# Two-layer transformer encoder with adaptive norms, mixed token mixers, gated feed-forward

A Trainium2 kernel in Tile, and a series of changes to it. Each change is traced through the code, then its result is given.

The kernel runs two encoder layers over 256 tokens held as two 128-row tiles, each layer being norm, mixers, output projection and a gated feed-forward of 5632 channels. Weights are loaded by DMA and either used exactly or split into a high and a low part, and TensorE sums most products in six `acc` banks while two `ms` banks take transposes, small sums and the `V` and `E` sums of `by_blocks`. Python queues interleave the work: `pending` holds the closing steps of a group until `flush`, `background` and `late["then"]` hold deferred steps, and `pump` draws modulation steps from the generator `mods` at the rate of the current phase. In the first layer's first four up-projection groups the shift for rows from 1024 on is missing from the products, and per-channel sums in `late["sums"]` add it afterwards. Dependencies follow the order in which the code issues its accesses, with manual order edges placed where the scheduler should prefer one ready instruction over another.

## The inputs

The reference program's inputs, by name, type and shape:

~~~text
x: float32 [1, 256, 2048]
c: float32 [1, 2048]
w_mod: float32 [2, 2048, 12288]
b_mod: float32 [2, 12288]
w_in: float32 [2, 2048, 4288]
gmlp_ln_g: float32 [2, 512]
gmlp_ln_b: float32 [2, 512]
gmlp_w_s: float32 [2, 4, 128, 128]
gmlp_b_s: float32 [2, 4, 128]
mla_q_norm: float32 [2, 384]
mla_w_uq: float32 [2, 384, 768]
mla_kv_norm: float32 [2, 256]
mla_w_ukv: float32 [2, 256, 1024]
sconv_w: float32 [2, 3, 512]
conf_w_dw: float32 [2, 31, 512]
conf_b_dw: float32 [2, 512]
conf_ln_g: float32 [2, 512]
conf_ln_b: float32 [2, 512]
w_out: float32 [2, 2048, 2048]
post_mix_g: float32 [2, 2048]
post_mix_b: float32 [2, 2048]
ffn_w_up: float32 [2, 2048, 11264]
ffn_w_conv: float32 [2, 3, 5632]
ffn_b_conv: float32 [2, 5632]
ffn_w_down: float32 [2, 5632, 2048]
post_ffn_g: float32 [2, 2048]
post_ffn_b: float32 [2, 2048]
~~~

## The kernel

This version passes the check below. Parts that the changes do not touch are left out, as marked.

~~~python
from contextlib import ExitStack
import concourse.bass as bass
import concourse.tile as tile
from concourse import mybir
from concourse._compat import with_exitstack
F32 = mybir.dt.float32
F32R = mybir.dt.float32r
AF = mybir.ActivationFunctionType
ALU = mybir.AluOpType
AX = mybir.AxisListType
P = 128
D = 2048
S = 256
DEPTH = 2
W_G = 512
KT = D // P
D_FF = 5632
NF = D_FF // P
Q_LORA = 384
KV_LORA = 256
HEADS = 4
IN_COLS = 4288
C_UV, C_Q, C_SB, C_SC, C_AG = 0, 1024, 1728, 2240, 3264
ALPHA = (2.0 * DEPTH) ** 0.25
LN_EPS = 1e-5
RMS_EPS = 1e-6
ATT_SCALE = 192.0 ** -0.5
NEG = -1e30
SHIFT_M, SCALE_M, GATE_M, SHIFT_F, SCALE_F, GATE_F = range(6)
RATES = [
    dict(B=1.3, attend=1.3, C=1.9, out=1.0, out_next=0.0, out_last=0.0, up_first=0.5, up_late=0.75, up_renewed=0.25, up=0.75, down=0.8, down_next=0.7, down_last=0.0),
    dict(D=1.0, U=0.0, V=0.0, B=0.0, C=0.0, E=1.1, attend=0.0, out=0.85, out_next=0.9, out_last=0.0, up_first=0.3, up_late=0.3, up_renewed=0.3, up=0.3, down=0.7, down_next=0.7, down_last=0.0),
]
STEPS = [
    dict(B=1, C=6, out=2, up=2),
    dict(U=6, B=(1, 4, 5, 5, 5, 5, 5, 5), C=4, E=8, out=0, up=2),
]
PLAIN_UNITS = 2
LATE = 8
MODS_AHEAD = 3
BATCHES = ((0, 4), (4, 4), (8, 4), (12, 4))
FEED_US, BLOCK_US, LEAD_US = 2.7, 0.432, 6.0
UQ_ORDER = [h * 192 + c for h in range(4) for c in range(128)] + [h * 192 + 128 + c for h in range(4) for c in range(64)]
PARAMS = 16 + 2 * (96 + 153 + 176)
class Packed:
    def __init__(self, nc, name, size):
        self.flat = nc.dram_tensor(f"in_{name}_dram", (size,), F32, kind="ExternalInput").ap()
        self.size, self.at, self.plan = size, 0, []
    def take(self, width, cut):
        at = self.at
        self.at += P * width
        assert self.at <= self.size
        self.plan.append((at, width, cut))
        return self.flat[at : at + P * width].rearrange("(p c) -> p c", p=P)
    def array(self, a):
        import numpy as np
        assert self.at == self.size == a.size
        flat = np.empty(self.size, np.float32)
        for at, width, cut in self.plan:
            flat[at : at + P * width] = cut(a).reshape(-1)
        return flat
def rows_of(l, k0, nk, c0, width):
    return lambda a: a[l, k0 * P : (k0 + nk) * P, c0 : c0 + width].reshape(nk, P, width).transpose(1, 0, 2)
@with_exitstack
def encoder_kernel(ctx: ExitStack, tc: tile.TileContext, A: dict, consts: bass.AP, out: bass.AP):
    nc = tc.nc
    pe, act, dve, pool = nc.tensor, nc.scalar, nc.vector, nc.gpsimd
    keep = ctx.enter_context(tc.tile_pool(name="keep", bufs=1))
    rawp = ctx.enter_context(tc.tile_pool(name="rawp", bufs=4))
    splitp = ctx.enter_context(tc.tile_pool(name="splitp", bufs=4))
    tmpp = ctx.enter_context(tc.tile_pool(name="tmpp", bufs=4))
    actp = ctx.enter_context(tc.tile_pool(name="actp", bufs=10))
    slotp = ctx.enter_context(tc.tile_pool(name="slotp", bufs=11))
    smallp = ctx.enter_context(tc.tile_pool(name="smallp", bufs=2))
    accp = ctx.enter_context(tc.tile_pool(name="accp", bufs=6, space=bass.MemoryType.PSUM))
    gatep = ctx.enter_context(tc.tile_pool(name="gatep", bufs=2))
    dramp = ctx.enter_context(tc.tile_pool(name="dramp", bufs=4, space=bass.MemoryType.DRAM))
    msp = ctx.enter_context(tc.tile_pool(name="msp", bufs=2, space=bass.MemoryType.PSUM))
    def raw_tile(name):
        return rawp.tile([P, 2048], F32, tag="raw", name=name)
    def tmp_tile(name):
        return tmpp.tile([P, 512], F32, tag="tmp", name=name)
    def ms_tile(name):
        return msp.tile([P, 512], F32, tag="ms", name=name)
    def acc_tile(name):
        return accp.tile([P, 512], F32, tag="acc", name=name)
    def mm(o, lhsT, rhs, start, stop):
        pe.matmul(o, lhsT, rhs, start=start, stop=stop, skip_group_check=True)
    def ident_act(o, i, scale, bias):
        return act.activation(out=o, in_=i, func=AF.Identity, scale=scale, bias=bias)
    def slot(name, dtype=F32):
        return slotp.tile([P, 1024], dtype, tag="slot", name=name)
    cst = keep.tile([P, 1024], F32, name="cst")
    nc.sync.dma_start(out=cst[:, 0:128], in_=consts[:, 0:128])
    ident = cst[:, 0:128]
    rot = cst[:, 128:256]
    idup = cst[0:64, 256:384]
# ... lines 98 to 100 left out
    ones_r = keep.tile([P, P], F32R, name="ones")
    ones = ones_r.bitcast(F32)
    pool.memset(ones, 1.0)
    mhalf = keep.tile([P, 4], F32, name="mhalf")
    pool.memset(mhalf, -0.5)
    rms_eps = keep.tile([P, 2], F32, name="rms_eps")
    pool.memset(rms_eps[:, 0:1], RMS_EPS / ATT_SCALE**2)
    pool.memset(rms_eps[:, 1:2], RMS_EPS)
    def power(o, i):
        return pool.tensor_tensor(out=o, in0=i, in1=mhalf[:, : i.shape[1]], op=ALU.pow)
    X = []
    for t in range(2):
        x_t = keep.tile([P, D], F32, name=f"x{t}")
        X.append(x_t)
    par = keep.tile([P, -(-PARAMS // 16) * 16], F32, name="par")
# ... lines 116 to 120 left out
    crep = keep.tile([P, D], F32, name="crep")
    for i in range(4):
        ps = acc_tile("ps_c")
        mm(ps, ones[0:1, :], crow[0:1, i * 512 : (i + 1) * 512], True, True)
        act.activation(out=crep[:, i * 512 : (i + 1) * 512], in_=ps, func=AF.Silu)
    at = [16 + l * 425 for l in range(DEPTH)]
    bcol = [par[:, at[l] : at[l] + 96] for l in range(DEPTH)]
    PM = [par[:, at[l] + 96 : at[l] + 249] for l in range(DEPTH)]
    PF = [par[:, at[l] + 249 : at[l] + 425] for l in range(DEPTH)]
    def plus_one(l, *ms):
        for m in ms:
            b = bcol[l][:, m * KT : (m + 1) * KT]
            dve.tensor_scalar(out=b, in0=b, scalar1=1.0, scalar2=None, op0=ALU.add)
    plus_one(0, SCALE_M)
    def rest_of_constants():
        nc.sync.dma_start(out=par[:, 112:PARAMS], in_=A["params"][:, 112:PARAMS])
        nc.sync.dma_start(out=cst[:, 128:1024], in_=consts[:, 128:1024])
        plus_one(0, SCALE_F, GATE_M, GATE_F)
        plus_one(1, SCALE_M, SCALE_F, GATE_M, GATE_F)
    MOD = {}
    last_step = [None]
    data_dep = mybir.DependencyInfo(mybir.DependencyClass.Sync, mybir.DependencyReason.DATA)
    order_dep = mybir.DependencyInfo(mybir.DependencyClass.NoSync, mybir.DependencyReason.DATA)
    def mod_block(l, m, kt, col):
        raw = raw_tile("wmod")
# ... lines 146 to 152 left out
    GATE = {}
    closed = []
    GATES = [(l, m) for l in range(DEPTH) for m in (GATE_M, GATE_F)]
    chores = []
    def chore():
        if chores and chores[0]():
            chores.pop(0)
    def mod_stream(order):
        for entry in order:
            yield from entry() if callable(entry) else column_steps(*entry)
        while chores:
            yield
            chore()
    columns = {}
    def column_steps(l, m, k0=0, k1=KT):
        if k0 == 0:
            columns[(l, m)] = [keep.tile([P, KT], F32, name=f"{n}_{l}_{m}") for n in ("sums", "mod")]
# ... lines 170 to 184 left out
    late = {"sums": keep.tile([P, 16], F32, name="late"), "then": [], "tasks": []}
    def late_row(cols):
        line = dramp.tile([P, KT - LATE], F32, name="line_late")
        pool.dma_start(out=line, in_=cols)
        late["row"] = gatep.tile([P, D], F32, tag="gate", name="late_row")[:, : (KT - LATE) * P]
# ... lines 190 to 206 left out
    def gate_rows(l, m, cols):
        line = dramp.tile([KT, P], F32, name=f"line_{l}_{m}")
        def turn():
            if pace["phase"].startswith("up"):
                return False
            ps = ms_tile("ps_gate")
            pe.transpose(ps[0:KT, 0:P], cols, ident)
            rows = keep.tile([KT, P], F32, tag="rows", name=f"rows_{l}_{m}")
            act.copy(rows, ps[0:KT, 0:P])
            nc.scalar.dma_start(out=line, in_=rows)
            return True
        def spread():
            if GATES.index((l, m)) > len(closed) + 1:
                return False
            g = gatep.tile([P, D], F32, tag="gate", name=f"gate_{l}_{m}")
# ... lines 222 to 231 left out
    def phase(l, name):
        pace["phase"] = name
        pace["rate"] = RATES[l][name]
    def pump():
        pace["credit"] += pace["rate"]
        while pace["credit"] >= 1.0:
            pace["credit"] -= 1.0
            next(mods, None)
# ... lines 240 to 252 left out
    def flush():
        while pending:
            pending.pop(0)()
    def drain_background():
        while background:
            background.pop(0)()
    def stream(load, products, bg=0):
        item = load()
        flush()
# ... lines 262 to 268 left out
    def held(i, kind):
        name, n = hold[kind]
        if n > 0:
            hold[kind][1] = n - 1
            tc.add_manual_dep(i.ins, name, order_dep, reason="the norm is what the next products wait for")
    exact_turn = [0]
    def weights(w, k0, nk, c0, width, exact=False, spare=0):
        w, l = w
        n = nk * width
        if exact:
            parts, per = [], min(nk, max(1, 1024 // width))
            for k in range(0, nk, per):
                if spare:
                    r = slot("wexact")
                else:
                    tag = ("whi", "wlo")[exact_turn[0] % 2]
                    exact_turn[0] += 1
                    r = splitp.tile([P, 1024], F32, tag=tag, name="wexact")
                m = per * width
                nc.sync.dma_start(out=r[:, :m], in_=w.take(m, rows_of(l, k0 + k, per, c0, width)))
                for j in range(per):
                    parts.append((r[:, j * width : (j + 1) * width], None))
            return parts
        raw = raw_tile("wraw")
        nc.sync.dma_start(out=raw[:, :n], in_=w.take(n, rows_of(l, k0, nk, c0, width)))
        per = max(1, 1024 // width)
        parts = []
        for k in range(0, nk, per):
            m = per * width
            if k < spare:
                hi, lo = slot("thi", F32R), slot("tlo", F32R)
            else:
                hi = splitp.tile([P, 1024], F32R, tag="whi", name="whi")
                lo = splitp.tile([P, 1024], F32R, tag="wlo", name="wlo")
            r = raw[:, k * width : k * width + m]
            held(act.copy(hi[:, :m], r), "cast")
            i = dve.tensor_tensor(out=lo[:, :m], in0=r, in1=hi[:, :m].bitcast(F32), op=ALU.subtract)
            held(i, "split")
            for j in range(per):
                parts.append((hi[:, j * width : (j + 1) * width], lo[:, j * width : (j + 1) * width]))
        return parts
    def act_pair(name):
        both = actp.tile([P, 4 * S], F32R, tag="act", name=name).rearrange("p (k h t) -> p k h t", k=2, h=2)
        return [both[:, :, 0, :], both[:, :, 1, :], both]
    hT = []
    def new_hT():
        hT[:] = [act_pair("hT") for _ in range(KT // 2)]
    last_cast = [None]
    def split(dst, src):
        hi, lo = dst[:2]
        last_cast[0] = act.copy(hi, src).ins.name
        dve.tensor_tensor(out=lo, in0=src, in1=hi.bitcast(F32), op=ALU.subtract)
    def group(w, c0, width, name, then, ntm=0, nk=2, hF=None, bg=0, spare=0):
        ncm = (width - 512 * ntm) // P
        box = {}
        def products(item, u):
            if u == 0:
                box["c"] = [acc_tile(f"{name}_c{i}") for i in range((ncm + 1) // 2)]
                box["t"] = [[acc_tile(f"{name}_t{t}{i}") for i in range(ntm)] for t in range(2)]
                box["h"] = list(hT)
            for part in (range(0, min(4, ncm)), range(4, ncm)):
                for k, (hi, lo) in enumerate(item):
                    kt = u * nk + k
                    st, sp = kt == 0, kt == KT - 1
                    for i in part:
                        o = box["c"][i // 2][:, (i % 2) * S : (i % 2 + 1) * S]
                        off = slice(i * P, (i + 1) * P)
                        first = st and i % 2 == 0
                        if lo is None:
                            mm(o, hi[:, off], hF(kt), first, sp)
                        else:
                            xh, xl = (h[:, kt % 2, :] for h in box["h"][kt // 2][:2])
                            mm(o, hi[:, off], xh, first, False)
                            mm(o, hi[:, off], xl, False, False)
                            mm(o, lo[:, off], xh, False, sp)
            for k, (hi, lo) in enumerate(item):
                kt = u * nk + k
                st, sp = kt == 0, kt == KT - 1
                for i in range(ntm):
                    off = slice(ncm * P + i * 512, ncm * P + (i + 1) * 512)
                    for t in range(2):
                        tok = slice(t * P, (t + 1) * P)
                        o = box["t"][t][i]
                        if lo is None:
                            mm(o, hF(kt)[:, tok], hi[:, off], st, sp)
                        else:
                            xh, xl = (h[:, kt % 2, tok] for h in box["h"][kt // 2][:2])
                            mm(o, xh, hi[:, off], st, False)
                            mm(o, xh, lo[:, off], False, False)
                            mm(o, xl, hi[:, off], False, sp)
        def load(u, spare=spare):
            return weights(w, u * nk, nk, c0, width, hF is not None, spare if u == 0 else 0)
        def end():
            then(box["c"], box["t"])
        return KT // nk, load, products, end, bg
    def group2(w, c0, name, then, bg=0, spare=0, apart=False):
        nk = 4
        box = {}
        def products(item, u):
            if u == 0:
                box["c"] = [acc_tile(f"{name}_c{i}") for i in range(4)]
                box["h"] = list(hT)
            if apart:
                for part in (range(0, 2), range(2, 4)) if u == 0 else (range(0, 4),):
                    for low in (0, 1):
                        for k, w_k in enumerate(item):
                            kt = u * nk + k
                            both = box["h"][kt // 2][2][:, kt % 2, :, :]
                            for i in part:
                                o, a = box["c"][i], w_k[low][:, i * P : (i + 1) * P]
                                if low:
                                    mm(o[:, :S], a, both[:, 0, :], False, kt == KT - 1)
                                else:
                                    mm(o, a, both.rearrange("p h t -> p (h t)"), kt == 0, False)
                return
            for part in (range(0, 2), range(2, 4)):
                for k, (hi, lo) in enumerate(item):
                    kt = u * nk + k
                    both = box["h"][kt // 2][2][:, kt % 2, :, :]
                    for i in part:
                        o = box["c"][i]
                        off = slice(i * P, (i + 1) * P)
                        mm(o, hi[:, off], both.rearrange("p h t -> p (h t)"), kt == 0, False)
                        mm(o[:, :S], lo[:, off], both[:, 0, :], False, kt == KT - 1)
        def load(u):
            return weights(w, u * nk, nk, c0, 512, False, spare if u == 0 else 0)
        return KT // nk, load, products, lambda: then(box["c"]), bg
    def latent_group(w, c0, name, then, hF=None, bg=0):
        nk = 2
        box = {}
        def products(item, u):
            if u == 0:
                box["wide"] = [acc_tile(f"{name}_w{t}")[:, 0:Q_LORA] for t in range(2)]
                box["narrow"] = [acc_tile(f"{name}_n{t}")[:, 0 : 704 - Q_LORA] for t in range(2)]
                box["h"] = list(hT)
            for k, (hi, lo) in enumerate(item):
                kt = u * nk + k
                st, sp = kt == 0, kt == KT - 1
                for t in range(2):
                    tok = slice(t * P, (t + 1) * P)
                    outs = ((box["wide"][t], slice(0, Q_LORA)), (box["narrow"][t], slice(Q_LORA, 704)))
                    if lo is None:
                        for o, c in outs:
                            mm(o, hF(kt)[:, tok], hi[:, c], st, sp)
                        continue
                    xh, xl = (h[:, kt % 2, tok] for h in box["h"][kt // 2][:2])
                    for o, c in outs:
                        mm(o, xh, hi[:, c], st, False)
                    for o, c in outs:
                        mm(o, xh, lo[:, c], False, False)
                    for o, c in outs:
                        mm(o, xl, hi[:, c], False, sp)
        def load(u):
            return weights(w, u * nk, nk, c0, 704, hF is not None)
        return KT // nk, load, products, lambda: then(box["wide"], box["narrow"]), bg
    hN, first = [], []
    def first_group(w, c0, then):
        parts = []
        for u in range(KT // 4):
            parts.extend(p for p, _ in weights(w, 4 * u, 4, c0, 512, True, int(u < 3)))
        def products(t):
            ps = acc_tile(f"first{t}")
            made = []
            for kt in range(KT):
                i = pe.matmul(
                    ps, hN[kt // 4][:, kt % 4, t * P : (t + 1) * P], parts[kt],
                    start=kt == 0, stop=kt == KT - 1, skip_group_check=True,
                )
                made.append(i.ins.name)
            pending.append(lambda: then(t, ps))
            return made
        first.append(products)
        flush()
        for u in range(KT // 4):
            pump()
    def run(g, ahead=0):
        units, load, products, end, bg = g
        loaded = []
        def get(u):
            while len(loaded) < min(u + 1 + (ahead if u > 0 else 0), units):
                loaded.append(load(len(loaded)))
            return loaded[u]
        for u in range(units):
            n = bg[u] if isinstance(bg, tuple) else bg
            stream(lambda: get(u), lambda item, u=u: products(item, u), n)
            pending.extend(postponed)
            postponed.clear()
        pending.append(end)
    last_norm, last_power = [None, None], [None]
    def rstd_of(stats, name, want_nmr):
        mv = smallp.tile([P, 2], F32, tag="mv", name=f"mv_{name}", bufs=4)
        dve.bn_aggr(out=mv, in_=stats)
        r = smallp.tile([P, 2], F32, tag="rs", name=f"rs_{name}", bufs=4)
# ... lines 462 to 468 left out
    def new_stats(name):
        return smallp.tile([P, 4, 6], F32, tag="stats", name=f"st_{name}", bufs=4)
    turned = {}
    def to_hN(t, q, r, l, m_shift, m_scale, after=None):
        xn = tmp_tile("xn")
        i = ident_act(xn, X[t][:, q * 512 : (q + 1) * 512], r[:, 0:1], r[:, 1:2])
        if t == 0 and q >= 2:
            tc.add_manual_dep(i.ins, turned[q - 2], order_dep, reason="the first blocks' products come first")
        ps = ms_tile("ps_xT")
        for j in range(4):
            i = pe.transpose(ps[:, j * P : (j + 1) * P], xn[:, j * P : (j + 1) * P], ident)
            if after is not None:
                tc.add_manual_dep(i.ins, after, order_dep, reason="the other tile's products come first")
# ... lines 482 to 498 left out
    CHUNKS = ((0, 1024), (1024, 512), (1536, 512))
    def out_proj(l, stage, w, src, order, gate_of, name, post_g, post_b, before, then, plain=0, bg=0):
# ... lines 501 to 503 left out
        def products(t, item, ps, u, nk):
            parts, acts = item
            for k, (hi, lo) in enumerate(parts):
                st = u == 0 and k == 0
                sp = (u + 1) * nk == nkt and k == nk - 1
                n = len(ps[t])
                cols = [slice(i * 512, (i + 1) * 512) for i in range(n)]
                ahi, alo = acts[k]
                ah = ahi[:, t * P : (t + 1) * P]
                if lo is None:
                    for i in range(n):
                        mm(ps[t][i], ah, hi[:, cols[i]], st, sp)
                    continue
                for i in range(n):
                    mm(ps[t][i], ah, hi[:, cols[i]], st, False)
                for i in range(n):
                    mm(ps[t][i], ah, lo[:, cols[i]], False, False)
                al = alo[:, t * P : (t + 1) * P]
                for i in range(n):
                    mm(ps[t][i], al, hi[:, cols[i]], False, sp)
# ... lines 524 to 531 left out
        def gains():
# ... lines 533 to 538 left out
            if then is not None:
                part = smallp.tile([P, 8], F32, tag="offs", name=f"offs_{name}")
# ... lines 541 to 551 left out
        def norm(t):
            gb = box["gb"]
            mv, r = rstd_of(stats[t], f"{name}p{t}", False)
            if then is not None:
                junk = acc_tile("junk")
                sums = smallp.tile([P, 16], F32, tag="sums", name=f"sums_{name}{t}")
                mean, below, early = sums[:, 10:11], sums[:, 11:12], sums[:, 12:13]
                about = smallp.tile([P, 1], F32, tag="about", name=f"about_{name}{t}")
# ... lines 560 to 588 left out
            if then is not None:
# ... lines 590 to 598 left out
                r2 = smallp.tile([P, 2], F32, tag="rs", name=f"rs_{name}r{t}", bufs=4)
# ... lines 600 to 610 left out
            def load(u, c0=c0, width=width, nk=nk, units=units, last=last):
                item = load_unit(u, c0, width, nk, units, last)
                if last and u == units - 1:
                    gains()
                return item
# ... lines 616 to 673 left out
    def mixers(l, w_in, Y, hF=None, first_mod=None, quarter=None):
        pm = PM[l]
        CW = lambda k, j: pm[:, k * 4 + j : k * 4 + j + 1]
        QG = lambda j: pm[:, 124 + j : 125 + j]
        KVG = lambda j: pm[:, 127 + j : 128 + j]
        SW = lambda k, j: pm[:, 129 + k * 4 + j : 130 + k * 4 + j]
        CB = lambda j: pm[:, 141 + j : 142 + j]
        CG = lambda j: pm[:, 145 + j : 146 + j]
        CLB = lambda j: pm[:, 149 + j : 150 + j]
        attended, stepped, scales = [], [], []
        def more_mods():
            pace["credit"] += RATES[l]["attend"]
            rate, pace["rate"] = pace["rate"], 0.0
            pump()
            pace["rate"] = rate
# ... lines 689 to 707 left out
        def gated_d(cps):
            Y["glu"] = slot("gluD").rearrange("p (j s) -> p j s", j=4)
            for b, t in joined(cps):
                act.activation(out=Y["glu"][:, 2 * b : 2 * b + 2, :], in_=t, func=AF.Sigmoid)
# ... lines 712 to 717 left out
        def conv_d(glu):
            yd = slot("convD").rearrange("p (j s) -> p j s", j=4)
            def tap(j, k):
                if k == 30:
                    ident_act(yd[:, j, :], glu[:, j, :], CW(30, j), CB(j))
                else:
# ... lines 724 to 731 left out
                    if scales:
                        tc.add_manual_dep(i.ins, scales.pop(), data_dep, reason="the power's operands share a port with this")
            scaled = []
            def taps(k):
# ... lines 736 to 739 left out
                if len(scaled) < 4:
                    scaled.append(actp.tile([P, 1024], F32, tag="act", name="scaled").rearrange("p (j s) -> p j s", j=4))
                t, n = scaled[(29 - k) % 4], S - 30 + k
                for j in range(4):
                    i = act.activation(out=t[:, j, :n], in_=glu[:, j, :n], func=AF.Copy, scale=CW(k, j))
                    if attended:
                        tc.add_manual_dep(i.ins, attended[0], order_dep, reason="the latents come first")
# ... lines 747 to 761 left out
        def norm_d(yd):
            box = {}
            def mean():
                Y["d"] = slot("yd").rearrange("p (j s) -> p j s", j=4)
                box["mean"] = ms_tile("ps_mean")
                for j in range(4):
                    mm(box["mean"][:, :S], ones, yd[:, j, :], j == 0, j == 3)
# ... lines 769 to 785 left out
            def deviation():
                rd = smallp.tile([P, 4], F32, tag="rd", name="rd")
# ... lines 788 to 797 left out
            def spread():
                box["r"] = ms_tile("ps_rD")
                mm(box["r"][:, :S], ones, box["dg"][:, :S], True, True)
            def scaled():
                for j in range(4):
                    dve.tensor_tensor(out=yd[:, j, :], in0=yd[:, j, :], in1=box["r"][:, :S], op=ALU.mult)
                for j in range(4):
                    act.activation(out=Y["d"][:, j, :], in_=yd[:, j, :], func=AF.Silu, scale=CG(j), bias=CLB(j))
# ... lines 806 to 814 left out
        def joined_u(cps):
            Y["a"] = slot("ya").rearrange("p (j s) -> p j s", j=4)
            for b, t in joined(cps):
                act.activation(out=Y["a"][:, 2 * b : 2 * b + 2, :], in_=t, func=AF.Gelu_apprx_tanh)
        def gelu_v(t, ps):
# ... lines 820 to 822 left out
            if hF is None:
                tc.add_manual_dep(i.ins, last_cast[0], order_dep, reason="the norm is what the next products wait for")
        def mix_v():
# ... lines 826 to 830 left out
            for t in range(2):
                st = smallp.tile([P, 1, 6], F32, tag="stA", name="stA")
# ... lines 833 to 862 left out
        def mix_b(wide, narrow):
            if hF is None:
                wq0, wq1, wkv = raw_tile("wq0"), raw_tile("wq1"), raw_tile("wkv")
                WQ = [wq0[:, 0:768], wq0[:, 768:1536], wq1[:, 0:768]]
                WKV = [wkv[:, 0:1024], wkv[:, 1024:2048]]
            else:
                WQ = [actp.tile([P, 1024], F32, tag="act", name=f"wq{j}")[:, 0:768] for j in range(3)]
                WKV = [actp.tile([P, 1024], F32, tag="act", name=f"wkv{j}") for j in range(2)]
# ... lines 871 to 884 left out
            ss = smallp.tile([P, 8], F32, tag="rr", name="ss")
            rr = smallp.tile([P, 8], F32, tag="rr", name="rr")
            def square(at, junk, ps, n):
                act.activation(out=junk, in_=ps, func=AF.Square, scale=float(n) ** -0.5, accum_out=ss[:, at : at + 1])
            for t in range(2):
# ... lines 890 to 901 left out
            def step():
                for _ in steps:
                    if hF is not None:
                        postponed.append(step)
                        return
            postponed.append(step)
        def attend(WQ, WKV, lat, q01, rr):
            qg = slot("qg")[:, :768].rearrange("p (j s) -> p j s", j=3)
            kvr = slot("kvr")[:, :768].rearrange("p (j s) -> p j s", j=3)
            def behind(i):
                if stepped:
                    tc.add_manual_dep(i.ins, stepped[0], order_dep, reason="these steps' weights land before the latents turn")
            def turn(ps, o, parts):
                for t in range(2):
                    n = parts[t].shape[1]
                    pe.transpose(ps[0:n, o + t * P : o + (t + 1) * P], parts[t], ident)
                return ps[:, o : o + S]
# ... lines 919 to 986 left out
            def softmax(blk, g):
# ... lines 988 to 996 left out
                sm = smallp.tile([P, 16], F32, tag="sm", name="sm", bufs=3)
# ... lines 998 to 1027 left out
                return pt
            def turned(pt, blk, g):
                ps = ms_tile("ps_pT")
                for i in range(4):
# ... lines 1032 to 1105 left out
        def joined_e(cps):
            for b, t in joined(cps):
                c = Y["c"][:, 2 * b : 2 * b + 2, :]
                dve.tensor_tensor(out=c, in0=c, in1=t, op=ALU.mult)
# ... lines 1110 to 1116 left out
        def mix_uv(cps):
            joined_u(cps)
            mix_v()
# ... lines 1120 to 1129 left out
    def by_blocks(l, w_in, hF, first_mod, quarter, mix_d, mix_u, gelu_v, mix_v, mix_b, mix_c, mix_e):
# ... lines 1131 to 1150 left out
        def load(kt, nk, c0, width):
            mods_for(kt + nk - 1)
            got = weights(w_in, kt, nk, c0, width, True)
            at["dma"] += FEED_US * nk * width / 2048
            at["pe"] = max(at["pe"], at["dma"] + 1.6, ready[kt + nk - 1]) + nk * width / P * BLOCK_US
            return [w for w, _ in got]
        def channels(ps, kt, w, start, stop):
            for i in range(w.shape[1] // P):
                o = ps[i // 2][:, (i % 2) * S : (i % 2 + 1) * S]
                mm(o, w[:, i * P : (i + 1) * P], hf(kt), start and i % 2 == 0, stop)
        def keep_part(g, ps):
            if len(parts[g]) < len(BATCHES) - 1:
                both = actp.tile([P, 1024], F32, tag="act", name=f"part{g}")
                for i in range(2):
                    act.copy(both[:, i * 512 : (i + 1) * 512], ps[i])
                parts[g].append(both)
            else:
                parts[g].append(ps)
        def total(g):
            *sums, ps = parts[g]
            for other in sums[1:]:
                dve.tensor_tensor(out=sums[0], in0=sums[0], in1=other, op=ALU.add)
            halves = [sums[0][:, i * 512 : (i + 1) * 512] for i in range(2)]
            for i in range(2):
                dve.tensor_tensor(out=halves[i], in0=ps[i], in1=halves[i], op=ALU.add)
# ... lines 1176 to 1178 left out
        for k0, nkt in BATCHES:
            accV = [ms_tile(f"V{l}_{t}") for t in range(2)]
            for kt in range(k0, k0 + nkt):
                d, uv = load(kt, 1, C_AG, 1024)[0], load(kt, 1, C_UV, 1024)[0]
                def product_v(kt=kt, uv=uv):
                    for t in range(2):
                        mm(accV[t], hf(kt)[:, t * P : (t + 1) * P], uv[:, 512:], kt == k0, kt == k0 + nkt - 1)
                def product_du(kt=kt, d=d, uv=uv):
                    channels(accD, kt, d, kt == 0, kt == KT - 1)
                    channels(accU, kt, uv[:, :512], kt == 0, kt == KT - 1)
                for product in (product_v, product_du) if kt == k0 + nkt - 1 else (product_du, product_v):
                    product()
            keep_part("V", accV)
            if k0 + nkt == KT:
# ... lines 1193 to 1197 left out
            for kt in range(k0, k0 + nkt, 2):
                es.extend(load(kt, 2, C_SB, 512))
            accE = [ms_tile(f"E{l}_{i}") for i in range(2)]
            for kt, w in enumerate(es, k0):
                channels(accE, kt, w, kt == k0, kt == k0 + nkt - 1)
# ... lines 1203 to 1205 left out
        phase(l, "B")
        run(latent_group(w_in, C_Q, f"B{l}", mix_b, hF=hf, bg=STEPS[l]["B"]))
        phase(l, "C")
        def mix_ce(cps, tps):
            mix_c(cps, tps)
            mix_e(sumE, None)
        run(group(w_in, C_SC, 1024, f"C{l}", mix_ce, hF=hf, bg=STEPS[l]["C"]), 2)
    def ffn_up(l, G):
        pf = PF[l]
        w = (A["ffn_w_up"], l)
        col = lambda k, j: pf[:, k * NF + j : k * NF + j + 1]
        for c0 in range(0, D_FF, 512):
            gi, j0 = c0 // 512, c0 // P
            phase(l, "up_first" if gi == 0 else "up_late" if gi == 1 else "up")
            def second(cps):
                out = []
                for b in range(2):
                    t = tmp_tile("second").rearrange("p (j s) -> p j s", j=2)
# ... lines 1224 to 1227 left out
            def gated(cps, j0=j0):
                G.append(slot("g").rearrange("p (j s) -> p j s", j=4))
                for i, t in enumerate(second(cps)):
                    dve.tensor_tensor(out=G[j0 // 4][:, i, :], in0=cps[i][:, :S], in1=t, op=ALU.add)
                conv(j0)
            def conv(j0):
                if l == 0 and j0 < 8:
                    late["then"].append([lambda j=j0 + i: gate_late(j) for i in range(4)])
                else:
                    background.extend([lambda j=j0 + i: gate_conv(j) for i in range(4)])
            def gate_late(j):
                x = G[j // 4][:, j % 4, :]
                at = j + j // 4 * 4
                ident_act(x, x, 1.0, late["sums"][:, at : at + 1])
                gate_conv(j)
            def gated_first(t, ps):
                if t == 0:
                    G.append(slot("g").rearrange("p (j s) -> p j s", j=4))
                rows = tmp_tile("gt")
                act.copy(rows, ps)
                pt = ms_tile("ps_gT")
                for j in range(4):
                    pe.transpose(pt[:, j * P : (j + 1) * P], rows[:, j * P : (j + 1) * P], ident)
                dve.tensor_copy(G[0][:, :, t * P : (t + 1) * P], pt.rearrange("p (j s) -> p j s", j=4))
                if t == 1:
                    conv(0)
            def gate_conv(j):
                x = G[j // 4][:, j % 4, :]
                u = tmp_tile("u")[:, :S]
                ident_act(u, x, col(2, j), col(3, j))
                for k, sh in ((1, 1), (0, 2)):
                    dve.scalar_tensor_tensor(
                        out=u[:, sh:], in0=x[:, : S - sh], scalar=col(k, j), in1=u[:, sh:], op0=ALU.mult, op1=ALU.add
                    )
                act.activation(out=x, in_=u, func=AF.Silu)
            def valued_late(cps, gi=gi):
                v = slot("value").rearrange("p (j s) -> p j s", j=4)
                for i, t in enumerate(second(cps)):
                    dve.tensor_tensor(out=v[:, i, :], in0=cps[i][:, :S], in1=t, op=ALU.add)
                def value(j):
                    g = G[gi][:, j, :]
                    dve.scalar_tensor_tensor(
                        out=g, in0=v[:, j, :], scalar=late["sums"][:, 8 * gi + 4 + j : 8 * gi + 5 + j], in1=g,
                        op0=ALU.add, op1=ALU.mult,
                    )
                late["then"].append([lambda j=j: (value(j), value(j + 1)) for j in (0, 2)])
            def valued(cps, j0=j0):
                drain_background()
                for i, t in enumerate(second(cps)):
                    dve.tensor_tensor(out=t, in0=cps[i][:, :S], in1=t, op=ALU.add)
                    g = G[j0 // 4][:, i, :]
                    dve.tensor_tensor(out=g, in0=g, in1=t, op=ALU.mult)
            if gi == 0:
                first_group(w, c0, gated_first)
            else:
                run(group2(w, c0, f"g{l}{gi}", gated))
            if gi < 2:
                phase(l, "up_renewed" if gi == 1 else "up_late")
            v = group2(w, D_FF + c0, f"v{l}{gi}", valued_late if l == 0 and gi < 2 else valued, bg=STEPS[l]["up"])
            run(renewing(v) if l == 0 and gi == 1 else v)
        assert not late["tasks"] and not late["then"]
    def renewing(g):
        units, load, products, end, bg = g
        def then(item, u):
            products(item, u)
            for kt in range(max(LATE, 4 * u), 4 * u + 4):
                h, col = hN[kt // 4][:, kt % 4, :], MOD[(0, SHIFT_F, kt)]
                hi, lo = (x[:, kt % 2, :] for x in hT[kt // 2][:2])
                ident_act(hi, h, 1.0, col)
                dve.scalar_tensor_tensor(
                    out=lo, in0=h, scalar=col, in1=hi.bitcast(F32), op0=ALU.add, op1=ALU.subtract
                )
        return units, load, then, end, bg
    def normed_T(hF):
        mvs, rs = [], []
        for t in range(2):
# ... lines 1304 to 1308 left out
            rs.append(r)
        powers = last_power[0].ins.name
        spare = acc_tile("spare")
        def warm(i, n):
            for _ in range(n):
                j = pe.matmul(spare[:, :P], ident, ident, start=True, stop=True, skip_group_check=True)
                tc.add_manual_dep(j.ins, i.ins.name, order_dep, reason="the transposes come first")
        def quarter(q, after):
            for t, (mv, r) in enumerate(zip(mvs, rs)):
# ... lines 1318 to 1320 left out
                xn = tmp_tile("xn")
                i = ident_act(xn, X[t][:, q * 512 : (q + 1) * 512], r[:, 0:1], r[:, 1:2])
                if after is not None:
                    tc.add_manual_dep(i.ins, after, order_dep, reason="the first block's products come first")
                ps = ms_tile("ps_xT")
                for j in range(4):
                    i = pe.transpose(ps[:, j * P : (j + 1) * P], xn[:, j * P : (j + 1) * P], ident)
                if q == 0:
                    warm(i, (8, 14)[t])
# ... lines 1330 to 1332 left out
    def first_mod_of(hF, powers):
        sums = {}
        def block(kt, m):
            if m == SHIFT_M:
                sums[kt] = keep.tile([P, 2], F32, name=f"sums_0_{kt}")
            i = mod_block(0, m, kt, sums[kt][:, m : m + 1])
            if m == SHIFT_M:
                if kt == 0:
                    tc.add_manual_dep(i.ins, powers, data_dep, reason="the power's operands share a port with this")
                return
            both = keep.tile([P, 2], F32, name=f"mod_0_{kt}")
# ... lines 1344 to 1349 left out
    def needs(l, *ms):
        def before():
            for m in ms:
                need(l, m)
        return before
    def modulated(l, m_shift, m_scale):
        made = []
        def then(t, r):
            if t == 0:
                hN[:] = [slot(f"hN{q}").rearrange("p (j s) -> p j s", j=4) for q in range(4)]
            for q in range(4):
                to_hN(t, q, r, l, m_shift, m_scale, made[11 + q] if t == 1 else None)
            made[:] = first[0](t)
            if t == 1:
                for kind, n in (("cast", 4), ("split", 4), ("mod", 6)):
                    hold[kind] = [last_norm[kind == "cast"].ins.name, n]
                first.clear()
                new_hT()
                for kt in range(0, KT, 2):
                    split(hT[kt // 2], hN[kt // 4][:, kt % 4 : kt % 4 + 2, :])
        return then
    def gate(l, m):
        def make():
            need(l, m)
            return GATE[(l, m)]
        return make
    for l in range(DEPTH):
        Y = {}
# ... lines 1378 to 1384 left out
        out_proj(
# ... lines 1386 to 1396 left out
            plain=PLAIN_UNITS if l == 0 else 0,
            bg=STEPS[l]["out"],
        )
        G = []
        ffn_up(l, G)
        phase(l, "down")
        out_proj(
            l,
            "down",
            (A["ffn_w_down"], l),
            lambda i, G=G: G[i],
# ... lines 1408 to 1416 left out
_PLAIN = ["x", "c", "post_mix_g", "post_mix_b", "post_ffn_g", "post_ffn_b"]
_PACKED = ["w_mod", "w_in", "w_out", "ffn_w_up", "ffn_w_down", "mla_w_uq", "mla_w_ukv"]
# ... lines 1419 to 1429 left out
def _gmlp(v):
    import numpy as np
    w = np.transpose(v["gmlp_w_s"], (0, 3, 1, 2)).reshape(DEPTH, P, W_G)
    rows = [v["gmlp_ln_g"], v["gmlp_ln_b"], v["gmlp_b_s"].reshape(DEPTH, W_G)]
    rows = [np.broadcast_to(r[:, None, :], (DEPTH, P, W_G)) for r in rows]
    return np.ascontiguousarray(np.concatenate([w] + rows, axis=2))
def _late(v):
    import numpy as np
    w = v["ffn_w_up"][0, LATE * P :].reshape(KT - LATE, P, 2 * D_FF)
    groups = [w[:, :, c : c + 512] for c in (0, D_FF, 512, D_FF + 512)]
    w = np.concatenate(groups, axis=2).reshape(KT - LATE, P, 8, 2, P)
    return np.ascontiguousarray(w.transpose(2, 4, 3, 1, 0).reshape(8, P, 2 * P * (KT - LATE)))
def _constants():
    import numpy as np
    eye = np.eye(128, dtype=np.float32)
    rot64 = np.zeros((64, 64), np.float32)
    for r in range(32):
        rot64[r + 32, r] = -1.0
        rot64[r, r + 32] = 1.0
    rot = np.zeros((128, 128), np.float32)
    rot[:64, :64] = rot64
    rot[64:, 64:] = rot64
    c = np.zeros((128, 1024), np.float32)
    c[:, 0:128] = eye
    c[:, 128:256] = rot
    c[0:64, 256:320] = eye[:64, :64]
    c[0:64, 320:384] = eye[:64, :64]
    c[0:64, 384:448] = rot64
    c[0:64, 448:512] = rot64
    inv = (10000.0 ** (-np.arange(0, 64, 2, dtype=np.float64) / 64.0)).astype(np.float32)
    ang = (np.arange(256, dtype=np.float32)[None, :] * inv[:, None]).astype(np.float32)
    c[:, 512:768] = np.tile(np.cos(ang.astype(np.float64)), (4, 1)).astype(np.float32)
    c[:, 768:1024] = np.tile(np.sin(ang.astype(np.float64)), (4, 1)).astype(np.float32)
    return c
def build(inputs):
# ... lines 1465 to 1469 left out
    direct = {name: v[name] for name in _PLAIN}
    direct.update(params=_params(v), gmlp=_gmlp(v), consts=_constants(), late=_late(v))
    for name, a in direct.items():
        a = np.ascontiguousarray(a)
        arrays[f"in_{name}_dram"] = a
        A[name] = nc.dram_tensor(f"in_{name}_dram", a.shape, F32, kind="ExternalInput").ap()
# ... lines 1476 to 1478 left out
    out = nc.dram_tensor("out_0_dram", (1, S, D), F32, kind="ExternalOutput").ap()
# ... lines 1480 to 1484 left out
def kernel(**inputs):
    from concourse.bass_utils import run_bass_kernel_spmd
    nc, arrays = build(inputs)
    r = run_bass_kernel_spmd(nc, [arrays], core_ids=[0])
    return r.results[0]["out_0_dram"]
~~~

## The check

Each version is built for the chip and then run in the instruction-level simulator with its race detector on. The run must end, and the outputs must be finite and agree with the reference within bounds. A version can fail by a data race (a PSUM bank conflict among them), a semaphore race, a deadlock, NaN or inf, wrong values, a read of memory that it has not written, or a refusal by the build. The simulator fills memory that was never written with NaN and refuses most reads of bytes that still belong to an earlier tile. Tile gives a tile its slot at its first write; tiles of one tag take their slots in the order in which the code first writes them, while other ready work may be reordered; a deadlock over slots is found when the kernel is built.

## Change 1, to the kernel above

~~~diff
--- before.py
+++ after.py
@@ -29,7 +29,7 @@
 SHIFT_M, SCALE_M, GATE_M, SHIFT_F, SCALE_F, GATE_F = range(6)
 RATES = [
     dict(B=1.3, attend=1.3, C=1.9, out=1.0, out_next=0.0, out_last=0.0, up_first=0.5, up_late=0.75, up_renewed=0.25, up=0.75, down=0.8, down_next=0.7, down_last=0.0),
-    dict(D=1.0, U=0.0, V=0.0, B=0.0, C=0.0, E=1.1, attend=0.0, out=0.85, out_next=0.9, out_last=0.0, up_first=0.3, up_late=0.3, up_renewed=0.3, up=0.3, down=0.7, down_next=0.7, down_last=0.0),
+    dict(D=1.0, U=0.0, V=0.0, B=0.0, C=0.0, E=1.3, attend=0.0, out=0.95, out_next=0.9, out_last=0.0, up_first=0.3, up_late=0.3, up_renewed=0.3, up=0.3, down=0.7, down_next=0.7, down_last=0.0),
 ]
 STEPS = [
     dict(B=1, C=6, out=2, up=2),
@@ -85,7 +85,7 @@
     def acc_tile(name):
         return accp.tile([P, 512], F32, tag="acc", name=name)
     def mm(o, lhsT, rhs, start, stop):
-        pe.matmul(o, lhsT, rhs, start=start, stop=stop, skip_group_check=True)
+        return pe.matmul(o, lhsT, rhs, start=start, stop=stop, skip_group_check=True)
     def ident_act(o, i, scale, bias):
         return act.activation(out=o, in_=i, func=AF.Identity, scale=scale, bias=bias)
     def slot(name, dtype=F32):
@@ -361,7 +361,7 @@
         def end():
             then(box["c"], box["t"])
         return KT // nk, load, products, end, bg
-    def group2(w, c0, name, then, bg=0, spare=0, apart=False):
+    def group2(w, c0, name, then, bg=0, spare=0, apart=False, inner=None):
         nk = 4
         box = {}
         def products(item, u):
@@ -388,8 +388,15 @@
                     for i in part:
                         o = box["c"][i]
                         off = slice(i * P, (i + 1) * P)
-                        mm(o, hi[:, off], both.rearrange("p h t -> p (h t)"), kt == 0, False)
-                        mm(o[:, :S], lo[:, off], both[:, 0, :], False, kt == KT - 1)
+                        high = mm(o, hi[:, off], both.rearrange("p h t -> p (h t)"), kt == 0, False)
+                        first = inner is not None and kt == 0
+                        if first and i > 0:
+                            tc.add_manual_dep(high.ins, box["low"], order_dep, reason="the turned sums come first")
+                        turned = inner(high) if first and i == 0 else None
+                        low = mm(o[:, :S], lo[:, off], both[:, 0, :], False, kt == KT - 1)
+                        if turned is not None:
+                            tc.add_manual_dep(low.ins, turned, order_dep, reason="the turned sums come between the two")
+                            box["low"] = low.ins.name
         def load(u):
             return weights(w, u * nk, nk, c0, 512, False, spare if u == 0 else 0)
         return KT // nk, load, products, lambda: then(box["c"]), bg
@@ -1214,6 +1221,7 @@
         pf = PF[l]
         w = (A["ffn_w_up"], l)
         col = lambda k, j: pf[:, k * NF + j : k * NF + j + 1]
+        turns = []
         for c0 in range(0, D_FF, 512):
             gi, j0 = c0 // 512, c0 // P
             phase(l, "up_first" if gi == 0 else "up_late" if gi == 1 else "up")
@@ -1245,12 +1253,21 @@
                     G.append(slot("g").rearrange("p (j s) -> p j s", j=4))
                 rows = tmp_tile("gt")
                 act.copy(rows, ps)
-                pt = ms_tile("ps_gT")
-                for j in range(4):
-                    pe.transpose(pt[:, j * P : (j + 1) * P], rows[:, j * P : (j + 1) * P], ident)
-                dve.tensor_copy(G[0][:, :, t * P : (t + 1) * P], pt.rearrange("p (j s) -> p j s", j=4))
-                if t == 1:
-                    conv(0)
+                def turn(behind=None):
+                    pt = ms_tile("ps_gT")
+                    for j in range(4):
+                        i = pe.transpose(pt[:, j * P : (j + 1) * P], rows[:, j * P : (j + 1) * P], ident)
+                        if behind is not None:
+                            tc.add_manual_dep(i.ins, behind, order_dep, reason="the first high product comes first")
+                    dve.tensor_copy(G[0][:, :, t * P : (t + 1) * P], pt.rearrange("p (j s) -> p j s", j=4))
+                    if t == 1:
+                        conv(0)
+                    return i.ins.name
+                turns.append(turn if t == 1 else turn())
+            def between(high):
+                first_turned, turn = turns
+                tc.add_manual_dep(high.ins, first_turned, order_dep, reason="the first tile's turned sums come first")
+                return turn(high.ins.name)
             def gate_conv(j):
                 x = G[j // 4][:, j % 4, :]
                 u = tmp_tile("u")[:, :S]
@@ -1283,7 +1300,9 @@
                 run(group2(w, c0, f"g{l}{gi}", gated))
             if gi < 2:
                 phase(l, "up_renewed" if gi == 1 else "up_late")
-            v = group2(w, D_FF + c0, f"v{l}{gi}", valued_late if l == 0 and gi < 2 else valued, bg=STEPS[l]["up"])
+            then = valued_late if l == 0 and gi < 2 else valued
+            inner = between if gi == 0 else None
+            v = group2(w, D_FF + c0, f"v{l}{gi}", then, bg=STEPS[l]["up"], inner=inner)
             run(renewing(v) if l == 0 and gi == 1 else v)
         assert not late["tasks"] and not late["then"]
     def renewing(g):
~~~

The change moves the second tile's transposes in `gated_first` into `turn`, called by `group2` between its first high and low products under added order dependencies, and raises two layer-1 rates. Two things are to be checked: whether the order edges and the `ms`, `acc` and `tmp` slots admit one schedule without a cycle, and whether every `gate_conv` reads `G[0]` after both halves are written.

In code order `products` issues the high product for kt 0 and i 0, the four transposes of `inner(high)`, the low product, then the other kt 0 highs. The edges run from `first_turned` to that high, from it to each transpose, from the last transpose to the low, and from `box["low"]` to the three later highs. Each leads from an earlier instruction to a later one, so they close no circle. `first0`, `first1` and the four `c` tiles make six, and `accp` has `bufs=6`. `pt` is read by the copy in the same `turn`. The waiting `rows` holds one of four `tmp` slots, while the group's own load takes only `raw`, `whi` and `wlo`. The raised rates bring `next(mods, None)` sooner, and `spread` still admits gate indices only to `len(closed) + 1`.

Tokens 0 to 127 of `G[0]` are written when `gated_first` runs for t 0. The second `turn` copies tokens 128 to 255 and only then calls `conv(0)`, which creates the lambdas for j 0 to 3. No `gate_conv` on `G[0]` exists before both writes are recorded, so its read waits for both.

Verdict: it passes the check.

Result: the version passed the check.

## Change 2, to the kernel above

This one passes the check and is taken as given; later changes start from it.

~~~diff
--- before.py
+++ after.py
@@ -28,8 +28,8 @@
 NEG = -1e30
 SHIFT_M, SCALE_M, GATE_M, SHIFT_F, SCALE_F, GATE_F = range(6)
 RATES = [
-    dict(B=1.3, attend=1.3, C=1.9, out=1.0, out_next=0.0, out_last=0.0, up_first=0.5, up_late=0.75, up_renewed=0.25, up=0.75, down=0.8, down_next=0.7, down_last=0.0),
-    dict(D=1.0, U=0.0, V=0.0, B=0.0, C=0.0, E=1.1, attend=0.0, out=0.85, out_next=0.9, out_last=0.0, up_first=0.3, up_late=0.3, up_renewed=0.3, up=0.3, down=0.7, down_next=0.7, down_last=0.0),
+    dict(B=1.3, attend=1.3, C=1.9, out=1.0, out_next=0.0, out_last=0.0, up_first=0.5, up_late=0.75, up_renewed=0.25, up=0.75, down=0.7, down_next=0.7, down_last=0.0),
+    dict(D=1.0, U=0.0, V=0.0, B=0.0, C=0.0, E=0.9, attend=0.0, out=0.6, out_next=0.6, out_last=0.0, up_first=0.3, up_late=0.3, up_renewed=0.3, up=0.3, down=0.7, down_next=0.7, down_last=0.0),
 ]
 STEPS = [
     dict(B=1, C=6, out=2, up=2),
~~~

## Change 3, on top of change 2

~~~diff
--- before.py
+++ after.py
@@ -1436,7 +1436,7 @@
 def _late(v):
     import numpy as np
     w = v["ffn_w_up"][0, LATE * P :].reshape(KT - LATE, P, 2 * D_FF)
-    groups = [w[:, :, c : c + 512] for c in (0, D_FF, 512, D_FF + 512)]
+    groups = [w[:, :, c : c + 1024] for c in (0, D_FF)]
     w = np.concatenate(groups, axis=2).reshape(KT - LATE, P, 8, 2, P)
     return np.ascontiguousarray(w.transpose(2, 4, 3, 1, 0).reshape(8, P, 2 * P * (KT - LATE)))
 def _constants():
~~~

The change makes `_late` pack 1024 gate columns followed by 1024 value columns, leaving the kernel's indexing of `late["sums"]` as it was. Two things are to be checked: whether the columns `gate_late` reads for `j` from 4 to 7 hold the sums of those gate columns, and whether the columns `value` reads for `gi == 0` hold the sums of its value columns.

`_late` cuts the packed 2048 columns into 8 pieces of 2 halves of 128, which gives 16 blocks for the 16 columns of `late["sums"]`. The version it starts from packs gate 0–511, value 0–511, gate 512–1023, value 512–1023, as blocks 0–3, 4–7, 8–11 and 12–15. `gate_late` computes `at = j + j // 4 * 4`, so j 4 to 7 read columns 8 to 11. The new list `(0, D_FF)` with width 1024 makes blocks 0–7 gate and 8–15 value. Columns 8 to 11 now hold the sums of value channels 0–511, and `ident_act` adds them to gate channels 512–1023.

`value` reads `8 * gi + 4 + j`, which is columns 4 to 7 for `gi == 0`. Those blocks are now gate channels 512–1023, and their sums are added to value channels 0–511. Gate j 0 to 3 and the values of `gi == 1`, at 12 to 15, still match.

Every column number read is the same as in the version it starts from, so no new memory is touched. Eight of the sixteen sums are exchanged, and the first layer's feed-forward is computed from wrong numbers.

Verdict: it gives wrong values.

Result: the version gave wrong values.

~~~text
output 0 (1, 256, 2048): relative error 1.634e-01 (under 2e-2 is asked for); farthest at (0, 109, 904): 0.04620935767889023 for 2.2987468242645264
~~~

## Change 4, on top of change 2

~~~diff
--- before.py
+++ after.py
@@ -1237,8 +1237,7 @@
                     background.extend([lambda j=j0 + i: gate_conv(j) for i in range(4)])
             def gate_late(j):
                 x = G[j // 4][:, j % 4, :]
-                at = j + j // 4 * 4
-                ident_act(x, x, 1.0, late["sums"][:, at : at + 1])
+                ident_act(x, x, 1.0, late["sums"][:, j : j + 1])
                 gate_conv(j)
             def gated_first(t, ps):
                 if t == 0:
@@ -1436,7 +1435,7 @@
 def _late(v):
     import numpy as np
     w = v["ffn_w_up"][0, LATE * P :].reshape(KT - LATE, P, 2 * D_FF)
-    groups = [w[:, :, c : c + 512] for c in (0, D_FF, 512, D_FF + 512)]
+    groups = [w[:, :, c : c + 1024] for c in (0, D_FF)]
     w = np.concatenate(groups, axis=2).reshape(KT - LATE, P, 8, 2, P)
     return np.ascontiguousarray(w.transpose(2, 4, 3, 1, 0).reshape(8, P, 2 * P * (KT - LATE)))
 def _constants():
~~~

The change makes `_late` pack all gate columns before all value columns and has `gate_late` read column `j` of `late["sums"]`, leaving the index in `value` as it was. Two things are to be checked: whether `8 * gi + 4 + j` names the matching value sum for both `gi`, and whether column `j` is written before `gate_late` reads it for every `j`.

`_late` now lists `(0, D_FF)` with width 1024, so of its 16 blocks of 128 columns, blocks 0–7 are gate channels 0–1023 and blocks 8–15 are value channels 0–1023. `value` still reads `8 * gi + 4 + j`. For `gi == 1` that is 12 to 15, value channels 512–1023, which matches. For `gi == 0` it is 4 to 7, which now hold gate channels 512–1023; the matching sums are in 8 to 11, and neither `value` nor `gate_late` reads those columns any more. The `dve.scalar_tensor_tensor` in `value` adds the wrong sum to `v[:, j, :]` for all four j and multiplies the result into `G[0]`.

`gate_late` reads column `j`, and under the new packing block `j` is gate block `j` for 0 to 7, so this index is right. Columns 0 to 3 are those it read for the first four j. Columns 4 to 7 are those `value` reads for `gi == 0`, whose entry joins `late["then"]` before the entry for j 4 to 7.

So no read of an unwritten column decides here. Value channels 0–511 of the first layer carry the sums of other weight columns, and the down projection spreads that error over the outputs.

Verdict: it gives wrong values.

Result: the version gave wrong values.

~~~text
output 0 (1, 256, 2048): relative error 1.141e-01 (under 2e-2 is asked for); farthest at (0, 21, 1072): -1.9006413221359253 for -0.01395324431359768
~~~
